# A change to a kernel

A Trainium2 kernel in raw Bass. Each change is traced through the code before it is run; then its result is given, and at the end why.

## The inputs

From the reference program:

~~~python
D_MODEL = 1024
BATCH = 1
SEQ = 1024
DEPTH = 1
DEC_BATCH = 8
DEC_SEQ = 8
PAST_LEN = 512
PAGE_SIZE = 128
DA_HEADS = 4
DA_HD = 64
DA_VD = 2 * DA_HD
DA_WIDTH = DA_HEADS * DA_VD
DA_QK = DA_HEADS * 2 * DA_HD
RW_HEADS = 8
RW_HD = 64
RW_WIDTH = RW_HEADS * RW_HD
RW_W_RANK = 64
RW_A_RANK = 64
RW_G_RANK = 128
RW_PROJ = 3 * RW_WIDTH + RW_W_RANK + RW_A_RANK + RW_G_RANK
RW_GN_EPS = 64e-5
MIX_WIDTH = DA_WIDTH + RW_WIDTH
IN_PROJ = 2 * DA_QK + DA_WIDTH + RW_PROJ
PEER_HEADS = 8
PEER_NKEYS = 128
PEER_EXPERTS = PEER_NKEYS * PEER_NKEYS
PEER_KD = 128
PEER_TOPK = 16
PEER_CHUNK = 128
ROPE_THETA = 10000.0
Q_BLOCK = 128
NORM_EPS = 1e-6
NEG_INF = -1e30
kernel_name = 'hybrid_diffattn_rwkv7_peer_step'
~~~

The reference program's inputs, by name, type and shape:

~~~text
x_prompt: float32 [1, 1024, 1024]
x_sample: float32 [8, 8, 1024]
cache_k: float32 [1, 40, 128, 4, 128]
cache_v: float32 [1, 40, 128, 4, 128]
state_wkv: float32 [1, 8, 8, 64, 64]
state_shift: float32 [1, 8, 1792]
page_table: int32 [8, 4]
attn_norm: float32 [1, 1024]
w_in: float32 [1, 1024, 3328]
w_out: float32 [1, 1024, 1024]
da_lambda_q1: float32 [1, 64]
da_lambda_k1: float32 [1, 64]
da_lambda_q2: float32 [1, 64]
da_lambda_k2: float32 [1, 64]
da_subln: float32 [1, 128]
rw_mu: float32 [1, 1792]
rw_w0: float32 [1, 512]
rw_w_up: float32 [1, 64, 512]
rw_a0: float32 [1, 512]
rw_a_up: float32 [1, 64, 512]
rw_g_up: float32 [1, 128, 512]
rw_k_k: float32 [1, 512]
rw_k_a: float32 [1, 512]
rw_r_k: float32 [1, 8, 64]
rw_ln_w: float32 [1, 512]
rw_ln_b: float32 [1, 512]
ffn_norm: float32 [1, 1024]
peer_wq: float32 [1, 1024, 2048]
peer_sub_keys: float32 [1, 8, 2, 128, 128]
peer_u: float32 [1, 16384, 1024]
peer_v: float32 [1, 16384, 1024]
final_norm: float32 [1024]
~~~

## The kernel

This version passes the check below. Parts that the changes do not touch are left out, as marked.

~~~python
from contextlib import ExitStack
import numpy as np
import concourse.bass as bass
from concourse import mybir
F32 = mybir.dt.float32
U32 = mybir.dt.uint32
I32 = mybir.dt.int32
ALU = mybir.AluOpType
ACT = mybir.ActivationFunctionType
AX_X = mybir.AxisListType.X
P = 128
D = 1024
KD = D // P
SEQ = 1024
PT = SEQ // P
NT = PT + 1
ROWS = NT * P
SB, ST = 8, 8
SROWS = SB * ST
PAST = 512
PAGE = 128
NPAGE = PAST // PAGE
H = 4
HD = 64
VD = 128
QK = H * 2 * HD
RH = 8
RD = 64
RW = RH * RD
RP = 3 * RW + 64 + 64 + 128
IN = 2 * QK + H * VD + RP
CH = 64
# ... lines 33 to 36 left out
PH = 8
# ... lines 38 to 41 left out
    def __init__(self, eng, sem, start=0, carrier=None, first=0):
        self.eng, self.sem, self.n, self.carrier = eng, sem, start + first, carrier
# ... lines 44 to 49 left out
class Mem:
    def __init__(self, nc, ctx, tag):
        self.nc, self.ctx, self.tag, self.sems = nc, ctx, tag, []
    def sb(self, name, shape, dt=F32):
        return self.ctx.enter_context(self.nc.sbuf_tensor(f"{self.tag}_{name}", shape, dt))
    def ps(self, name, shape, dt=F32):
        return self.ctx.enter_context(self.nc.psum_tensor(f"{self.tag}_{name}", shape, dt))
    def sem(self, name, from_zero=False):
        sem = self.nc.alloc_semaphore(f"{self.tag}_{name}")
        if not from_zero:
            self.sems.append(sem)
        return sem
    def prime(self):
        engines = (self.nc.sync, self.nc.gpsimd, self.nc.tensor, self.nc.scalar, self.nc.vector)
        for n, s in enumerate(self.sems):
            engines[n % 5].sem_inc(s, ONE)
        self.nc.all_engine_barrier()
def carry(eng, carrier):
    eng.sem_inc(carrier, 1)
def rows(t, n=P):
    return bass.ds(t * P, n)
# ... lines 71 to 78 left out
LAST = NT - 1
NBUF = 9
NZ = 4
QW = 2 * NK
NJ = P // 8
# ... lines 84 to 86 left out
NPAIR = RH // 2
# ... lines 88 to 90 left out
IG = 512
NG = (IN + IG - 1) // IG
NQ, NV = 2 * QK // IG, (2 * QK + H * VD) // IG
CW = 2 * QW
# ... lines 95 to 109 stand in the diff
        order += [("T", c, 0), ("T", c, 1), ("R", c - 1, 0), ("R", c - 1, 1)]
# ... lines 111 to 120 stand in the diff
IP_STEPS = len(IP) + 3
IP_FIRST = IP.index(("fold", 0, 0))
# ... lines 123 to 132 stand in the diff
DURING = tuple((("tm", t + 2), ("at", t + 2), ("op", t + 2)) for t in range(LAST - 1))
COST = {"gap": 3.0, "tm": 1.9, "at": 1.3, "op": 2.2, "topk": 1.8}
# ... lines 135 to 139 left out
SB_STEPS = 6
SB_LEAD = 10
SB_LONG = 12
# ... lines 143 to 165 left out
def merged(streams):
# ... lines 167 to 169 left out
    order = []
# ... lines 171 to 175 left out
def pulls():
    plan = []
    for t, items in enumerate(DURING):
# ... lines 179 to 186 left out
        if i != len(costs):
            raise ValueError("steps are left over")
    return plan + [0] * (LAST * PER - len(plan))
# ... lines 190 to 199 stand in the diff
    return tuple(order), tuple(before)
def peer(nc, T):
    slots = [(t, j, h) for t in range(NT) for j in range(NJ if t < LAST else NJ // 2) for h in range(PH)]
    TOTAL = len(slots)
    loads = [("w_in", n) for n in range(NG)] + [("peer_wq", n) for n in range(NC)]
    loads += [("w_in", n) for _ in PASSES[1:] for n in range(NG)]
    plan = pulls()
# ... lines 207 to 215 stand in the diff
        first = TOPK_FROM if t < LAST - 1 else TOPK_FROM_LAST
        n = TOPK_TO - first
        return min(max(k + 1 - first, 0), n) * TOPK_STEPS // n - min(max(k - first, 0), n) * TOPK_STEPS // n
    def run(slot, stage):
# ... lines 220 to 240 left out
        if next(front, "end") != "end":
            raise ValueError("steps are left over")
    def load_of(g):
        t, n = UNITS[g]
# ... lines 245 to 251 stand in the diff
        eng.wait_ge(ip["copied"], copied_of(units))
# ... lines 253 to 259 stand in the diff
    def last_of(load):
        return max(g for g in range(NU) if load_of(g) == load)
    def last_unit(t):
        return UNITS.index((t, NG - 1))
    def rotated_of(units):
# ... lines 265 to 270 stand in the diff
    kept_rows = nc.dram_tensor("scratch_kept_rows", (ROWS, RP), F32, kind="Internal").ap()
    moved_rows = nc.dram_tensor("scratch_moved_rows", (1 + ROWS, RP), F32, kind="Internal").ap()
    moved_shift = nc.dram_tensor("scratch_moved_shift", (SB, RP), F32, kind="Internal").ap()
    wk_rows = nc.dram_tensor("scratch_wk_rows", (NC, P, 4, KD * NK), F32, kind="Internal").ap()
    with ExitStack() as ctx:
        m = Mem(nc, ctx, "pe")
        ident = m.sb("ident", [P, P])
        st = m.sb("st", [P, 24])
# ... lines 279 to 282 left out
        by8 = m.sb("by8", [P, NJ])
        lane = m.sb("lane", [P, 8])
        mod32 = m.sb("mod32", [P, 4, 32])
        pick = m.sb("pick", [P, 8, TOPK])
# ... lines 287 to 294 stand in the diff
            top = Mem(nc, early, "pe").sb("top", [P, 2, 2, TOPK])
        partf = m.sb("partf", [P, 2, 2, TOPK])
        with ExitStack() as early:
            topi = Mem(nc, early, "pe").sb("topi", [P, 2, 2, TOPK], U32)
# ... lines 299 to 319 left out
        cum = m.sb("cum", [P, P])
        cum_x = m.sb("cum_x", [P, P])
        tot = m.sb("tot", [P, SB])
        tri = m.sb("tri", [P, 2, CH])
        lev = m.sb("lev", [P, LEVELS, CH])
        state = m.sb("state", [P, NPAIR, RD])
# ... lines 326 to 334 left out
            ip_xT = e.sb("xT", [P, MOST, KD, P])
            ip_o = e.sb("o", [P, 2, 3, IG])
            ip_turn = e.sb("turn", [P, 2, 512])
# ... lines 338 to 340 left out
        buf = [m.sb(f"buf{b}", [P, 2 * D]) for b in range(NBUF)]
        hnR = m.sb("hnR", [P, 2, D])
        hn = m.sb("hn", [P, D])
# ... lines 344 to 348 left out
        y = m.sb("y", [P, 4, QUART])
        mix = m.sb("mix", [P, D])
# ... lines 351 to 360 stand in the diff
            keys = e.sb("keys", [P, PH, 2, NK])
            wqT = e.sb("wqT", [P, 2, D])
            wkc = e.sb("wkc", [P, 2, KD, NK])
        with ExitStack() as early:
            e = Mem(nc, early, "tm")
            big = e.sb("big", [P, NPAIR, SB, CH])
            sstate = e.sb("sstate", [P, NPAIR, SB, RD])
            seq_of = e.sb("seq_of", [P, SB, CH])
            seq_row = e.sb("seq_row", [P, SB])
        with ExitStack() as early:
            e = Mem(nc, early, "at")
            kp = [e.sb(f"kp{i}", [P, NPAGE, QK]) for i in range(2)]
            vp = [e.sb(f"vp{i}", [P, NPAGE, H * VD]) for i in range(2)]
        m.sb("old_keys", [P, 2 * H * SEQ])
        ip_xs = [ip_x[:], kv[:, PT - 1].rearrange("p a b -> p (a b)")]
        with ExitStack() as early:
            e = Mem(nc, early, "tm")
            ps = e.sb("ps", [P, RP])
# ... lines 379 to 395 left out
                R_ = i_.sb("R", [P, W])
# ... lines 397 to 454 left out
        with ExitStack() as early:
            e = Mem(nc, early, "op")
            with ExitStack() as inner:
                op_mT = Mem(nc, inner, "op").sb("mT", [P, KD, P])
            op_hn = e.sb("hn", [P, D])
            op_h = e.sb("h", [P, D])
            with ExitStack() as inner:
# ... lines 462 to 467 stand in the diff
        psO = m.ps("psO", [P, 4, QUART])
        psH = m.ps("psH", [P, 512])
        psW = m.ps("psW", [P, 512])
        B = m.ps("B", [P, 4, 512])
        def sems(tag, names):
            return {n: m.sem(f"{tag}_{n}") for n in names.split()}
        first_in = m.sem("first_in")
        const_in = m.sem("const_in")
# ... lines 476 to 487 stand in the diff
        ip_stored = [m.sem(f"ip_stored{i}") for i in range(2)]
        wk = sems("wk", "keys_in done")
        wk_stored = [m.sem(f"wk_stored{i}") for i in range(2)]
        wk_out = [m.sem(f"wk_out{i}") for i in range(2)]
        s = sems("tm", """act_part dve_part p_in sstate_in lo_turned lora_done cum_done turned copied
            paired masked ml_ready x_done x_copied y_done t_ready sp_ready r_done r_copied sa_done sa_copied yy_done
            st_done state_ready big_ready y_centered y_squared y_sum y_root out_ready state_stored""")
        at = sems("at", """k_in q_in v_in lam_dots lam_exp turned copied scored
            max_ready exp_done A_ready A_turned AT_ready pv_done o_copied o_squared o_sums o_root o_ready
            page_in pidx_ready sconst_in kp_turned kp_copied ATs_done ATs_copied pickw_ready oT_copied""")
        kp_in = [m.sem(f"at_kp_in{i}") for i in range(2)]
        vp_in = [m.sem(f"at_vp_in{i}") for i in range(2)]
# ... lines 500 to 511 left out
        def stored_of(units, i):
            return sum(48 if n >= NV else 16 for _, n in UNITS[i:units:2])
# ... lines 514 to 516 left out
        def _(sp):
            def project_stored(units):
                for i in range(2):
                    sp.wait_ge(ip_stored[i], stored_of(units, i))
# ... lines 521 to 526 left out
            def load_x(t):
                sp.dma_start(ip_xs[t % 2], T["x"][rows(t), :]).then_inc(ip_x_in[t % 2], 16)
            def load_rope(t):
                sp.dma_start(ip_rope[:, t % MOST], T["rope"][rows(t), :, :]).then_inc(ip_rope_in[t % MOST], 16)
# ... lines 531 to 554 left out
            def project(part):
                for i in range(*part):
                    if i == 0:
                        load_x(0)
# ... lines 559 to 567 stand in the diff
                        if kind == "unit" and q_ == 1 and last_of(load_of(g)) == g and load_of(g) + 2 < len(loads):
                            sp.wait_ge(ip["done"], g + 1)
                            load_w(load_of(g) + 2)
                        if kind == "fold" and FOLD[g][0] == "T" and FOLD[g][1] % 4 == 3 and FOLD[g][2] == 1:
                            sp.wait_ge(wk["done"], g + 1)
                            load_w(fold_load(FOLD[g][1]) + 2)
                    if 2 <= i < len(IP) + 2:
                        kind, g, q_ = IP[i - 2]
# ... lines 576 to 582 left out
                        if kind == "turn" and q_ == 1 and g + 2 < NT:
                            sp.wait_ge(ip["summed"], g + 1)
                            load_x(g + 2)
                            if g + 2 < MOST:
# ... lines 587 to 619 stand in the diff
            def mix_in_time(t):
                for k in tm_labels(t):
                    if k == 2:
                        if t:
                            sp.wait_ge(op["scores_done"], NC * t)
                        sp.dma_start(mix[:, 0:QK], T["q"][rows(t), :]).then_inc(at["q_in"], 16)
# ... lines 626 to 632 stand in the diff
                        sp.wait_ge(s["t_ready"], LEVELS * t + (LEVELS if t < LAST else SLEVELS))
                        sp.dma_start(at_k[:], T["k_all"][rows(t), :]).then_inc(at["k_in"], 16)
                    if k == 64 and t == LAST:
                        sp.wait_ge(s["state_ready"], 2 * PT)
                        sp.dma_start(T["wkv_p"], state[:]).then_inc(s["state_stored"], 16)
                        sp.wait_ge(s["state_ready"], 2 * PT + 1)
                        sp.dma_start(T["wkv_s"], sstate[:]).then_inc(s["state_stored"], 16)
# ... lines 640 to 672 left out
            def project_out(t):
# ... lines 674 to 679 left out
                for k in range(OP_STEPS):
                    if k == 0:
# ... lines 682 to 686 left out
                        sp.dma_start(op_h[0:R], T["x"][rows(t, R), :]).then_inc(op["h_in"], 16)
                    if k == 6:
                        sp.wait_ge(op["turned"], 2 * t + 2)
                        sp.dma_start(op_gf[:], T["ffn_norm"].partition_broadcast(P)).then_inc(op["gf_in"], 16)
                    if k == 14:
                        sp.wait_ge(op["summed"], 2 * t + 2)
                        load_wk(0)
                        load_wk(1)
                    if k == 15:
                        sp.wait_ge(op["added"], t + 1)
# ... lines 697 to 729 stand in the diff
                for x in range(4):
# ... lines 731 to 742 left out
            def slot(n):
# ... lines 744 to 750 left out
                    store_y(t - 1)
# ... lines 752 to 758 stand in the diff
            sp.wait_ge(f["y_stored"], 64 * NT)
            sp.wait_ge(s["state_stored"], 32)
        @block.gpsimd
        def _(pool):
# ... lines 763 to 766 left out
            nc.gpsimd.memset(state[:], 0.0).then_inc(set_up, 1)
            nc.gpsimd.memset(wa_0[:], 0.0).then_inc(set_up, 1)
            nc.gpsimd.memset(ones[:], 1.0).then_inc(set_up, 1)
            def constants():
# ... lines 771 to 779 left out
                pool.dma_start(moved_rows[0:1, :], none[:, 0:RP]).then_inc(ip["edge_stored"], 16)
# ... lines 781 to 786 left out
                pool.dma_start(wa_up[64:128, :], T["rw_a_up"]).then_inc(tm_const_in, 16)
# ... lines 788 to 801 stand in the diff
            def project_out(t):
                for _ in range(OP_STEPS):
                    yield
            def attend(t):
# ... lines 806 to 809 left out
                def pages_of(dst, src, sem, b):
                    for n in range(NPAGE):
# ... lines 812 to 823 stand in the diff
                        if k - SB_STEPS * b == 9 and b + 2 < SB:
                            pool.wait_ge(at["kp_turned"], 2 * b + 2)
                            pages_of(kp, "cache_k", kp_in, b + 2)
                        if k - SB_STEPS * b == 17 and b + 2 < SB:
                            pool.wait_ge(at["pv_done"], PT * H + b + 1)
# ... lines 829 to 852 left out
        def _(pe):
            pe.wait_ge(first_in, 16 * FIRST_IN)
            def project(part):
                for i in range(*part):
                    kind, g, q_ = IP[i] if i < len(IP) else ("end", 0, 0)
                    if kind == "turn":
                        pe.wait_ge(ip_x_in[g % 2], 16 * (g // 2 + 1))
                        if g or q_:
                            pe.wait_ge(ip["xT"], 2 * g + q_)
                        for k in range(4 * q_, 4 * q_ + 4):
                            last = nc.tensor.transpose(psW[:, k % 4 * P:(k % 4 + 1) * P], ip_xs[g % 2][:, k * P:(k + 1) * P], ident[:])
                        last.then_inc(ip["turned"], 1)
                    if kind == "unit":
                        t, n = UNITS[g]
# ... lines 867 to 874 stand in the diff
                            elif g > ALONE:
                                evicted(pe, g)
                            elif g >= 3 and UNITS[g - 3][1] < NQ:
                                pe.wait_ge(ip["rotated"], rotated_of(g - 2))
                            elif g >= 3:
                                pe.wait_ge(ip["copied"], copied_of(g - 2))
# ... lines 881 to 884 left out
                        if q_ == 1:
                            last.then_inc(ip["done"], 1)
                    if kind == "fold":
                        fold_keys(g)
                    yield
            def fold_keys(u):
# ... lines 891 to 897 stand in the diff
                if what == "T":
# ... lines 899 to 912 left out
            def from_state(n, pr, cp, bank, smp):
# ... lines 914 to 917 left out
                for i in range(2):
                    hp = slice(64 * i, 64 * i + 64)
                    dst = B[cp, 0, (4 * n + pr) * CH:(4 * n + pr + 1) * CH] if i else B[cp, bank, pr * P:pr * P + CH]
# ... lines 921 to 923 left out
            def mix_in_time(t):
                if t == 0:
                    pe.wait_ge(tm_const_in, 16 * TM_CONSTS_IN)
                for t in (t,):
# ... lines 928 to 930 left out
                    for k in tm_labels(t):
# ... lines 932 to 936 left out
                        if k == 10:
                            pe.wait_ge(s["act_part"], NA * t + LO_COPIED)
                            for n in range(2):
                                half = slice(64 * n, 64 * n + 64)
                                nc.tensor.matmul(B[0:R, 1 + n, :], ones[half, 0:R], wa_0[half, :], start=True, stop=False)
                                nc.tensor.matmul(B[0:R, 1 + n, :], loT[half, 0, 0:R], wa_up[half, :], start=False, stop=True)
                            nc.tensor.matmul(B[0:R, 3, :], loT[:, 1, 0:R], g_up[:], start=True, stop=True
# ... lines 944 to 950 stand in the diff
                            for n in range(NPAIR):
                                last = nc.tensor.matmul(B[:, 1, n * NS:(n + 1) * NS], lw[0:R, n * P:(n + 1) * P],
                                                        tot[0:R, 0:NS], start=True, stop=True)
                            last.then_inc(s["cum_done"], 1)
                        if k in (19, 20):
                            if k == 19:
                                pe.wait_ge(s["dve_part"], ND * t + SCALED)
                                pe.wait_ge(s["act_part"], NA * t + E_READY)
# ... lines 959 to 964 left out
                        if k in (22, 23):
                            n = k - 22
                            pe.wait_ge(s["copied"], 4 * t + 4)
                            for h in range(RH):
                                hp = slice(64 * (h % 2), 64 * (h % 2) + 64)
                                for cc in range(G):
                                    tok = slice(cc * CH, (cc + 1) * CH)
                                    dst = B[cc * CH:(cc + 1) * CH, (1, 2, 3, 0)[2 * n + h % 2], (h // 2) * P:(h // 2 + 1) * P]
# ... lines 973 to 1170 left out
            def project_out(t):
                R = rows_of(t)
                for k in range(OP_STEPS):
# ... lines 1174 to 1180 left out
                    if 6 <= k < 14:
                        half, n0 = (k - 6) // 4, (k - 6) % 4 * 2
                        if n0 == 0:
                            pe.wait_ge(op["copied"], 2 * t + 2)
# ... lines 1185 to 1189 left out
                        if n0 == 6:
                            last.then_inc(op["summed"], 1)
# ... lines 1192 to 1198 stand in the diff
                    if 19 <= k < 19 + 3 * NC and (k - 19) % 3 < 2:
                        n_, q_ = (k - 19) // 3, (k - 19) % 3
                        if q_ == 0:
                            pe.wait_ge(op["hnT"], 2 * t + 2)
                            pe.wait_ge(wk_in[n_ % 2], 16 * (2 * t + n_ // 2 + 1))
# ... lines 1204 to 1209 left out
            def topk(t):
                for k in range(TOPK_STEPS):
# ... lines 1212 to 1222 left out
                    if k == TOPK_STEPS - 2:
                        pe.wait_ge(c["idx_ready"], t + 1)
                        pe.wait_ge(c["gateE_ready"], t + 1)
                        for h in range(PH):
                            last = nc.tensor.matmul(psW[:, PER + h * NJ:PER + (h + 1) * NJ],
                                                    spread[:, h].rearrange("p i k -> p (i k)"), by8[:], start=True, stop=True)
                        last.then_inc(c["gate_turned"], 1)
                    yield
# ... lines 1231 to 1241 stand in the diff
                nc.tensor.matmul(psW[:, 0:4], mod32[:].rearrange("p x r -> p (x r)"), st[:, 4:8],
                                 start=True, stop=True).then_inc(f["y_summed"], 1)
            def v_sum(n):
# ... lines 1245 to 1248 left out
                turn = j % 4
# ... lines 1250 to 1271 left out
        def _(act):
            act.wait_ge(set_up, 7)
            def project(part):
                for i in range(*part):
                    kind, g, q_ = IP[i - 1] if 1 <= i <= len(IP) else ("end", 0, 0)
# ... lines 1277 to 1305 left out
            def mix_in_time(t):
                for t in (t,):
                    R, smp = rows_of(t), int(t == LAST)
                    G = 1 if smp else 2
# ... lines 1310 to 1316 stand in the diff
                                                 scale=0.5).then_inc(s["act_part"], 1)
                            act.wait_ge(s["act_part"], NA * t + LO_TANH)
                            nc.scalar.activation(lo[0:R, 128:256], lo[0:R, 128:256], ACT.Copy, bias=0.5,
                                                 scale=0.5).then_inc(s["act_part"], 1)
                        if k == 7:
                            act.wait_ge(s["dve_part"], ND * t + KK_SCALED)
# ... lines 1323 to 1444 left out
            def project_out(t):
                R = rows_of(t)
                for k in range(OP_STEPS):
# ... lines 1448 to 1466 left out
                    if k >= 21 and k % 3 == 0 and (k - 21) // 3 < NC:
                        n_ = (k - 21) // 3
# ... lines 1469 to 1497 left out
            def root_y(t):
                act.wait_ge(f["y_summed"], t + 1)
# ... lines 1500 to 1506 stand in the diff
                    act.wait_ge(f["gl_ready"], n // PH + 1)
                act.wait_ge(f["gelu_done"], n + 1)
                if n >= NZ:
                    act.wait_ge(f["v_used"], n - NZ + 1)
                nc.scalar.activation(Z[:, n % NZ, 24:32], gl[:, n // PH % 2, h, :], ACT.Copy,
                                     scale=gelu[:, col:col + 1]).then_inc(f["Z_ready"], 1)
# ... lines 1513 to 1537 left out
        def _(dve):
# ... lines 1539 to 1567 left out
                nc.vector.tensor_scalar(rope, rope, ip_r[:, 2, t:t + 1], None, ALU.mult).then_inc(ip["scaled"], 1)
# ... lines 1569 to 1585 left out
            def split(g):
# ... lines 1587 to 1594 left out
            def project(part):
                for i in range(*part):
                    if 1 <= i <= len(IP):
                        kind, g, q_ = IP[i - 1]
# ... lines 1599 to 1604 left out
                        if kind == "fold" and FOLD[g][2] == 1:
                            fold_keys(g)
                    if 2 <= i < len(IP) + 2:
                        kind, g, q_ = IP[i - 2]
                        if kind == "turn" and q_ == 1:
                            scale_rope(g)
                    if i == IP_FIRST:
                        dve.wait_ge(ip["mu_in"], 32)
                        nc.vector.tensor_tensor(p[0:SB, :], p[0:SB, :], mu[0:SB, :], ALU.mult).then_inc(ip["shifted"], 1)
                        constants()
                    yield
            def fold_keys(u):
                what, c_, _ = FOLD[u]
                dve.wait_ge(wk["done"], u + 1)
# ... lines 1619 to 1628 left out
            def mix_in_time(t):
                if t == 0:
                    dve.wait_ge(tm_const_in, 16 * TM_CONSTS_IN)
                for t in (t,):
# ... lines 1633 to 1641 left out
                    for k in tm_labels(t):
                        if k == 3:
                            if t in (0, LAST):
# ... lines 1645 to 1654 stand in the diff
                        if k == 8:
                            dve.wait_ge(s["act_part"], NA * t + KK_SQUARED)
                            nc.vector.reduce_sum(hs[0:R, 0, :], heads(e_in[0:R]), axis=AX_X).then_inc(s["dve_part"], 1)
                        if k == 10:
                            dve.wait_ge(s["act_part"], NA * t + KK_ROOT)
# ... lines 1660 to 1678 left out
                            nc.vector.tensor_tensor(kq[0:R], kk[0:R], e_bef[0:R], ALU.mult).then_inc(s["dve_part"], 1)
# ... lines 1680 to 1815 left out
                            nc.vector.tensor_copy(kv[:, t, 0, :], B[:, 0, :]).then_inc(at["copied"], 1)
# ... lines 1817 to 1855 left out
            def attend_sample():
                for k in range(SB_LEAD):
                    if k == 4:
# ... lines 1859 to 1861 left out
                        nc.vector.tensor_scalar(pidx[:], pagef[:], float(PAGE), prow[:, 0:1], ALU.mult,
                                                ALU.add).then_inc(at["pidx_ready"], 1)
                        chain(nc.vector.scalar_tensor_tensor(coefl[:], coef[:, 1:2], lam[:, 3:4], coef[:, 0:1], ALU.mult,
                                                                ALU.add))
                        chain(nc.vector.memset(QB[:], 0.0))
                    if k == 5:
# ... lines 1868 to 1876 stand in the diff
                                part_ = slice(cc * HD, (cc + 1) * HD)
                                last = nc.vector.tensor_scalar(
# ... lines 1879 to 1884 stand in the diff
                            dve.wait_ge(at["scored"], 2 * PT * H + b + 1)
                            chain(nc.vector.tensor_tensor(B[:, 3, 0:ST], B[:, 3, 0:ST], new_mask[:], ALU.add))
# ... lines 1887 to 1890 left out
                        if kb == 7:
                            dve.wait_ge(at["exp_done"], 2 * PT * H + b + 1)
# ... lines 1893 to 1907 left out
            def project_out(t):
                R = rows_of(t)
                for k in range(OP_STEPS):
                    if k == 14:
                        dve.wait_ge(op["summed"], 2 * t + 2)
                        dve.wait_ge(op["h_in"], 16 * (t + 1))
                        nc.vector.tensor_tensor(op_h[0:R], op_h[0:R], B[0:R, 2:4, :].rearrange("p b n -> p (b n)"),
                                                ALU.add).then_inc(op["added"], 1)
                    if k == 16:
# ... lines 1917 to 1923 stand in the diff
                R = rows_of(t)
# ... lines 1925 to 2031 left out
            def slot(n):
# ... lines 2033 to 2038 left out
                if t and n == begin(t) + SUM_LAG - 1:
# ... lines 2040 to 2046 stand in the diff
                    norm_y(t - 1)
# ... lines 2048 to 2123 left out
    T, arrays = {}, {}
    for name, v in a.items():
        arrays[f"in_{name}"] = v
        T[name] = nc.dram_tensor(f"in_{name}", v.shape, mybir.dt.from_np(v.dtype), kind="ExternalInput").ap()
    for name, shape in OUTS.items():
        T[name] = nc.dram_tensor(f"out_{name}", shape, F32, kind="ExternalOutput").ap()
    for name, shape in SCRATCH.items():
        T[name] = nc.dram_tensor(f"scratch_{name}", shape, F32, kind="Internal").ap()
# ... lines 2132 to 2135 left out
    state = ws.reshape(2, RD, RH // 2, SB, RD).transpose(3, 2, 0, 4, 1).reshape(1, SB, RH, RD, RD)
# ... lines 2137 to 2142 left out
~~~

## The check

Each version is built for the chip and then run in the instruction-level simulator with its race detector on. The run must end, and the outputs must be finite and agree with the reference within bounds. A version can fail by a data race, a semaphore race, a deadlock, NaN or inf, wrong values, a read of memory that it has not written, or a refusal by the build. The simulator fills memory that was never written with NaN and refuses most reads of bytes that still belong to an earlier tile.

## Change 1, to the kernel above

~~~diff
--- before.py
+++ after.py
@@ -95,15 +95,15 @@
 NC = PH * QW // CW
 MOST = 4
 NU = NG * NT
-PASSES = ((0,), (1, 2, 3, 4), (5, 6, 7, 8))
+PASSES = ((0, 1), (2, 3, 4, 5), (6, 7, 8))
+N0 = NG * len(PASSES[0])
 UNITS = tuple((t, n) for tiles in PASSES for n in range(NG) for t in tiles)
+SHIFT_AT = UNITS.index((PASSES[1][0], NV))
 def turns_after(g):
-    t, n = UNITS[g]
-    if g < NG - 1:
-        return [(g // 2 + 1, g % 2)]
-    early = {(1, 0): [(4, 0)], (2, 0): [(4, 1)], (1, NG - 1): [(5, 0)], (2, NG - 1): [(5, 1), (6, 0)],
-             (3, NG - 1): [(6, 1)], (5, 0): [(7, 0), (7, 1)], (6, 0): [(8, 0), (8, 1)]}
-    return early.get((t, n), [])
+    after = {(0, 1): [(2, 0)], (1, 1): [(2, 1)], (0, 3): [(3, 0)], (1, 3): [(3, 1)],
+             (1, NG - 1): [(4, 0), (4, 1), (5, 0), (5, 1)], (2, NG - 1): [(6, 0)], (3, NG - 1): [(6, 1), (7, 0)],
+             (4, NG - 1): [(7, 1)], (6, 0): [(8, 0), (8, 1)]}
+    return after.get(UNITS[g], [])
 def fold_order():
     order = [("T", 0, 0), ("T", 0, 1)]
     for c in range(1, 2 * PH):
@@ -111,10 +111,10 @@
     return tuple(order + [("R", 2 * PH - 1, 0), ("R", 2 * PH - 1, 1)])
 FOLD = fold_order()
 def projection_steps():
-    steps = [("turn", 0, 0), ("turn", 0, 1)]
+    steps = [("turn", t, half) for t in PASSES[0] for half in range(2)]
     for g in range(NU):
         steps += [("unit", g, 0), ("unit", g, 1)] + [("turn", t, half) for t, half in turns_after(g)]
-        if g == NG - 1:
+        if g == N0 - 1:
             steps += [("fold", u, 0) for u in range(len(FOLD))]
     return tuple(steps)
 IP = projection_steps()
@@ -123,10 +123,9 @@
 IP_COST = {"unit": 3.4, "turn": 1.0, "fold": 1.0, "end": 0.5}
 def ip_cost(i):
     return IP_COST[IP[i][0] if i < len(IP) else "end"]
-IP_HALF = IP.index(("unit", 5 * NG + 2, 0))
+IP_HALF = IP.index(("unit", N0 + 2 * NG - 1, 0))
 ALONE = NU
-EXTRA = 2
-EXTRA_UNTIL = (2 * 128 - 16, 4 * 128 - 16)
+HELD = 5
 FILL = (((("ip", (0, IP_FIRST)),),),
         ((("ip", (IP_FIRST, IP_HALF)),), (("gap", 4), ("tm", 0), ("at", 0), ("op", 0))),
         ((("ip", (IP_HALF, IP_STEPS)),), (("tm", 1), ("at", 1), ("op", 1)), (("topk", 0),)))
@@ -190,10 +189,9 @@
 def rows_of(t):
     return P if t < LAST else SROWS
 def buffer_order(total):
-    last, order, before = [-1] * (NBUF + EXTRA), [], []
+    last, order, before = [-1] * (NBUF), [], []
     for n in range(total):
-        free = [NBUF + i for i in range(EXTRA) if n < EXTRA_UNTIL[i]] + list(range(NBUF))
-        b = min(free, key=lambda i: last[i])
+        b = min(range(NBUF), key=lambda i: last[i])
         order.append(b)
         before.append(last[b])
         last[b] = n
@@ -207,9 +205,9 @@
     home, before = buffer_order(TOTAL)
     uses = [home[:n + 1].count(home[n]) for n in range(TOTAL)]
     FIRST_IN, CONSTS_IN, TM_CONSTS_IN = 2, 7, 15
-    NA, ND = 9, 4
+    NA, ND = 9, 3
     LO_TANH, LO_READY, KK_SQUARED, LO_COPIED, KK_ROOT, G_COPIED, ZA_TANH, LW_READY, E_READY = range(1, 1 + NA)
-    MIXED, KK_SCALED, KK_SUM, SCALED = range(1, 1 + ND)
+    KK_SCALED, KK_SUM, SCALED = range(1, 1 + ND)
     def begin(t):
         return min(t * PER, TOTAL)
     def topk_pulls(t, k):
@@ -245,7 +243,7 @@
         i = next(i for i, tiles in enumerate(PASSES) if t in tiles)
         return NG * i + n + (NC if i else 0)
     def bank_of(g):
-        return (g if g < NG else g + len(FOLD)) % 3
+        return (g if g < N0 else g + len(FOLD)) % 3
     def evicted(eng, units):
         if rotated_of(units):
             eng.wait_ge(ip["rotated"], rotated_of(units))
@@ -253,7 +251,7 @@
     def fold_load(c_):
         return NG + c_ // 4
     def fold_bank(u):
-        return (NG + u) % 3
+        return (N0 + u) % 3
     def fold_evicted(u):
         half = FOLD[u][2]
         return half, sum(1 for v_ in FOLD[:u + 1] if v_[2] == half)
@@ -265,6 +263,10 @@
         return sum(1 for _, n in UNITS[:units] if n < NQ)
     def copied_of(units):
         return sum(1 for _, n in UNITS[:units] if n >= NQ)
+    def added_of(units):
+        return 16 * sum(1 if t < LAST else 2 for t, n in UNITS[:units] if n >= NV)
+    def mixed_of(t):
+        return added_of(last_unit(t) + 1)
     def cols_of(n):
         return min(IG, IN - n * IG)
     hn_rows = nc.dram_tensor("scratch_hn_rows", (ROWS, D), F32, kind="Internal").ap()
@@ -287,8 +289,8 @@
         gl = m.sb("gl", [P, 2, PH, 8])
         gateT = m.sb("gateT", [P, 2, PH, NJ])
         idx = m.sb("idx", [P, 2, PH * NJ], U32)
-        dot = m.sb("dot", [P, NBUF + EXTRA])
-        gelu = m.sb("gelu", [P, NBUF + EXTRA])
+        dot = m.sb("dot", [P, NBUF])
+        gelu = m.sb("gelu", [P, NBUF])
         Z = m.sb("Z", [P, NZ, 56])
         scores = m.sb("scores", [P, PH, QW])
         with ExitStack() as early:
@@ -351,10 +353,6 @@
         with ExitStack() as early:
             e = Mem(nc, early, "at")
             kv = e.sb("kv", [P, PT, 2, H * P])
-        with ExitStack() as early:
-            e = Mem(nc, early, "pe")
-            e.sb("hold_kv", [P, 4 * D])
-            buf += [e.sb(f"buf{NBUF + i}", [P, 2 * D]) for i in range(EXTRA)]
         with ExitStack() as early:
             e = Mem(nc, early, "wk")
             e.sb("hold_kv", [P, D])
@@ -462,6 +460,11 @@
                 w_out = Mem(nc, inner, "op").sb("w", [P, KD, D])
             wkr = e.sb("wkr", [P, 2, 4, KD, NK])
         op_gf = mix
+        held = [hn[:]] + [kv[:, t].rearrange("p a b -> p (a b)") for t in (4, 6, 7)] + [hn[:]]
+        def hn_of(t):
+            return held[t] if t < HELD else hn[:]
+        def normed(t):
+            return held[t] if t < HELD else op_hn[:]
         m.sb("work_part", [P, 10 * D])
         with ExitStack() as early:
             ipB = Mem(nc, early, "ip").ps("B", [P, 3, 512])
@@ -476,12 +479,12 @@
         tm_const_in = m.sem("tm_const_in")
         set_up = m.sem("set_up")
         dve_chain = m.sem("dve_chain")
-        gathered = [m.sem(f"gathered{b}") for b in range(NBUF + EXTRA)]
+        gathered = [m.sem(f"gathered{b}") for b in range(NBUF)]
         f = sems("fg", """hn_in y_in gy_in pick_ready hnR_done hnR_ready gl_ready dotted gelu_done Z_ready v_used out_taken
             y_squared y_summed y_root y_ready y_stored""")
         c = sems("tk", """sc_read best_read below_ready exp_done idxE_ready idx_turned idx_ready gateE_ready gate_turned
             gate_ready""")
-        ip = sems("ip", "summed squared scaled turned xT done rotated copied split mu_in shifted edge_stored")
+        ip = sems("ip", "summed squared scaled turned xT done rotated copied split mu_in shifted edge_stored mixed")
         ip_rope_in = [m.sem(f"ip_rope_in{i}") for i in range(MOST)]
         ip_w_in = [m.sem(f"ip_w_in{i}") for i in range(2)]
         ip_x_in = [m.sem(f"ip_x_in{i}") for i in range(2)]
@@ -559,9 +562,9 @@
                         for dst, name in ((ident, "ident"), (ip_g, "attn_norm")):
                             sp.dma_start(dst[:], T[name]).then_inc(first_in, 16)
                         load_w(0)
+                        load_x(1)
+                        load_rope(0)
                         load_w(1)
-                        load_rope(0)
-                        load_x(1)
                         load_rope(1)
                     if 1 <= i <= len(IP):
                         kind, g, q_ = IP[i - 1]
@@ -587,33 +590,19 @@
                                 load_rope(g + 2)
                     if i == IP_FIRST + 2:
                         sp.wait_ge(at["lam_dots"], 1)
-                        sp.wait_ge(ip["edge_stored"], 32)
                         load_p(0)
                     yield
             def fold_stored():
                 for i in range(2):
                     sp.wait_ge(wk_stored[i], 16 * PH)
-            def load_kept(t):
-                project_stored(last_unit(t) + 1)
-                sp.dma_start(p[:], kept_rows[rows(t), :]).then_inc(s["p_in"], 16)
-            def load_moved(t):
-                project_stored(last_unit(t) + 1)
-                sp.dma_start(ps[:], moved_rows[t * P:t * P + P, :]).then_inc(s["p_in"], 16)
             def load_p(t):
                 R = rows_of(t)
-                if t < LAST:
-                    load_moved(t)
-                    load_kept(t)
-                else:
-                    project_stored(last_unit(t) + 1)
-                    sp.dma_start(p[0:R], kept_rows[SEQ:SEQ + R, :]).then_inc(s["p_in"], 16)
-                    for b in range(SB):
-                        sp.dma_start(ps[b * ST + 1:(b + 1) * ST, :],
-                                     moved_rows[1 + SEQ + b * ST:SEQ + (b + 1) * ST, :]).then_inc(s["p_in"], 16)
-                    sp.dma_start(ps[0:R:ST, :], moved_shift).then_inc(s["p_in"], 16)
-                    for dst, n in ((sstate, "state"), (seq_of, "seq_of"), (seq_row, "seq_row"), (cum, "cum_s"), (tot, "tot_s"),
-                                   (tri, "tri_s")):
-                        sp.dma_start(dst[:], T[n]).then_inc(s["sstate_in"], 16)
+                sp.wait_ge(ip["mixed"], mixed_of(t))
+                sp.dma_start(ps[0:R], kept_rows[rows(t, R), :]).then_inc(s["p_in"], 16)
+            def load_sample_consts():
+                for dst, n in ((sstate, "state"), (seq_of, "seq_of"), (seq_row, "seq_row"), (cum, "cum_s"), (tot, "tot_s"),
+                               (tri, "tri_s")):
+                    sp.dma_start(dst[:], T[n]).then_inc(s["sstate_in"], 16)
             def load_w_out(part):
                 k = (slice(1, 6), slice(6, 8), slice(0, 1))[part]
                 sp.dma_start(w_out[:, k], T["w_out"].rearrange("(k p) n -> p k n", p=P)[:, k]).then_inc(w_out_in[part], 16)
@@ -626,7 +615,7 @@
                         if t == 1:
                             fold_stored()
                         if t in (4, 6):
-                            sp.wait_ge(f["v_used"], 1 + max(n for n in range(TOTAL) if home[n] == NBUF + t // 2 - 2))
+                            sp.wait_ge(f["hnR_done"], 2 * NJ * (t - 2))
                         if t < LAST:
                             sp.dma_start(kv[:, t, 1, :], T["v_all"][rows(t), :]).then_inc(at["v_in"], 16)
                     if k == 50:
@@ -697,33 +686,28 @@
                         sp.dma_start(T["h"][rows(t, R), :], op_h[0:R]).then_inc(op["h_stored"], 16)
                     if k == 17:
                         sp.wait_ge(op["hn_ready"], t + 1)
-                        sp.dma_start(hn_rows[rows(t, R), :], op_hn[0:R]).then_inc(op["hn_stored"], 16)
+                        if t >= HELD:
+                            sp.dma_start(hn_rows[rows(t, R), :], op_hn[0:R]).then_inc(op["hn_stored"], 16)
                     if k in (21, 24):
                         sp.wait_ge(op["scores_done"], NC * t + (k - 18) // 3)
                         load_wk((k - 21) // 3 + 2)
                     if k == 25 and t < LAST:
                         sp.wait_ge(op["hn_turned"], 2 * t + 2)
                         sp.wait_ge(op["h_stored"], 16 * (t + 1))
-                        sp.wait_ge(op["hn_stored"], 16 * (t + 1))
-                        if t + 1 < LAST:
-                            load_moved(t + 1)
-                    if k == 29 and t < LAST:
+                        if t >= HELD:
+                            sp.wait_ge(op["hn_stored"], 16 * (t - HELD + 1))
+                        load_p(t + 1)
+                    if k == 29 and t + 1 == LAST:
                         sp.wait_ge(op["scores_done"], NC * t + NC - 1)
-                        if t + 1 < LAST:
-                            load_kept(t + 1)
-                        else:
-                            load_p(t + 1)
+                        load_sample_consts()
                     yield
             def topk(t):
                 for k in range(TOPK_STEPS):
-                    if t == 0 and k == 2:
-                        load_hn(0)
                     yield
             def load_hn(t):
                 R = rows_of(t)
-                sp.wait_ge(op["hn_stored"], 16 * (t + 1))
-                if t:
-                    sp.wait_ge(f["hnR_done"], 2 * NJ * t)
+                sp.wait_ge(op["hn_stored"], 16 * (t - HELD + 1))
+                sp.wait_ge(f["hnR_done"], 2 * NJ * t)
                 sp.dma_start(hn[0:R, :], hn_rows[rows(t, R), :]).then_inc(f["hn_in"], 16)
             def load_gy(t):
                 sp.wait_ge(c["gate_turned"], t + 1)
@@ -752,7 +736,7 @@
                 if t and k == 32:
                     sp.wait_ge(f["y_stored"], 64 * t)
                     load_y(t)
-                if t < LAST and k == 118:
+                if HELD <= t + 1 <= LAST and k == 118:
                     load_hn(t + 1)
             run(slot, {"ip": project, "tm": mix_in_time, "at": attend, "op": project_out, "topk": topk})
             store_y(LAST)
@@ -788,14 +772,38 @@
                 pool.dma_start(g_up[:], T["rw_g_up"]).then_inc(tm_const_in, 16)
                 for dst, n in ((eye[:], "eye"), (cum[:], "cum_p"), (tot[:, 0:4], "tot_p"), (tri[:], "tri_p"), (lev[:], "levels")):
                     pool.dma_start(dst, T[n]).then_inc(tm_const_in, 16)
-                pool.wait_ge(ip["shifted"], 1)
-                pool.dma_start(moved_shift, p[0:SB, :]).then_inc(ip["edge_stored"], 16)
             def project(part):
                 for i in range(*part):
                     if i == 0:
                         pool.wait_ge(set_up, 7)
                         constants()
-                    yield
+                    if 2 <= i < len(IP) + 2:
+                        kind, g, q_ = IP[i - 2]
+                        if kind == "unit" and q_ == 1 and UNITS[g][1] >= NV:
+                            add_moved(g)
+                    yield
+            def add_moved(g):
+                t, n = UNITS[g]
+                cols = slice((n - NV) * IG, (n - NV) * IG + cols_of(n))
+                for i in range(2):
+                    pool.wait_ge(ip_stored[i], stored_of(g + 1, i))
+                if t == 0:
+                    pool.wait_ge(ip["edge_stored"], 16)
+                if g == SHIFT_AT:
+                    pool.wait_ge(ip["shifted"], 1)
+                    pool.dma_start(moved_shift, p[0:SB, :]).then_inc(ip["edge_stored"], 16)
+                if t == LAST:
+                    pool.wait_ge(ip["edge_stored"], 32)
+                if added_of(g):
+                    pool.wait_ge(ip["mixed"], added_of(g))
+                if t < LAST:
+                    pool.dma_start(kept_rows[rows(t), cols], moved_rows[t * P:(t + 1) * P, cols], accum_op=ALU.add
+                                   ).then_inc(ip["mixed"], 16)
+                    return
+                kept = kept_rows[rows(LAST, SROWS), cols].rearrange("(b s) n -> b s n", s=ST)
+                moved = moved_rows[1 + SEQ:1 + SEQ + SROWS, cols].rearrange("(b s) n -> b s n", s=ST)
+                pool.dma_start(kept[:, 1:ST, :], moved[:, 0:ST - 1, :], accum_op=ALU.add).then_inc(ip["mixed"], 16)
+                pool.dma_start(kept[:, 0, :], moved_shift[:, cols], accum_op=ALU.add).then_inc(ip["mixed"], 16)
             def mix_in_time(t):
                 for _ in tm_labels(t):
                     yield
@@ -812,12 +820,16 @@
                         pool.indirect_dma_start(dst[b % 2][:, n, :], None, T[src], bass.IndirectOffsetOnAxis(
                             ap=pidx[:, b * NPAGE + n:b * NPAGE + n + 1], axis=0)).then_inc(sem[b % 2], 16)
                 for k in range(SB_LEAD):
-                    if k == SB_LEAD - 1:
+                    if k == SB_LEAD - 4:
                         pool.wait_ge(at["pidx_ready"], 1)
                         pool.wait_ge(s["state_stored"], 32)
-                        for b in range(2):
-                            pages_of(kp, "cache_k", kp_in, b)
-                            pages_of(vp, "cache_v", vp_in, b)
+                        pages_of(kp, "cache_k", kp_in, 0)
+                    if k == SB_LEAD - 3:
+                        pages_of(vp, "cache_v", vp_in, 0)
+                    if k == SB_LEAD - 2:
+                        pages_of(kp, "cache_k", kp_in, 1)
+                    if k == SB_LEAD - 1:
+                        pages_of(vp, "cache_v", vp_in, 1)
                     yield
                 for k in range(SB_STEPS * (SB - 1) + SB_LONG):
                     for b in range(SB):
@@ -867,8 +879,8 @@
                         load = load_of(g)
                         if q_ == 0:
                             pe.wait_ge(ip["xT"], 2 * t + 2)
-                            if NG <= g < NG + 3:
-                                half, n_ = fold_evicted(len(FOLD) + g - NG - 3)
+                            if N0 <= g < N0 + 3:
+                                half, n_ = fold_evicted(len(FOLD) + g - N0 - 3)
                                 pe.wait_ge(wk_out[half], n_)
                             elif g == ALONE:
                                 pe.wait_ge(c["gate_ready"], 1)
@@ -891,7 +903,7 @@
                 what, c_, half = FOLD[u]
                 h, cc, load = c_ // 2, c_ % 2, fold_load(c_)
                 if u < 3:
-                    pe.wait_ge(ip["copied"], copied_of(NG + u - 2))
+                    pe.wait_ge(ip["copied"], copied_of(N0 + u - 2))
                 else:
                     i, n = fold_evicted(u - 3)
                     pe.wait_ge(wk_out[i], n)
@@ -944,7 +956,7 @@
                                              ).then_inc(s["lora_done"], 1)
                         if k == 14:
                             pe.wait_ge(s["act_part"], NA * t + LW_READY)
-                            pe.wait_ge(s["dve_part"], ND * t + MIXED)
+                            pe.wait_ge(s["p_in"], 16 * (t + 1))
                             nc.tensor.matmul(B[0:R, 0, :], cum[0:R, 0:R], lw[0:R, :], start=True, stop=True)
                             nc.tensor.matmul(B[0:R, 2, :], cum_x[0:R, 0:R], lw[0:R, :], start=True, stop=True)
                             NS = SB if smp else 4
@@ -1192,7 +1204,7 @@
                     if k == 17:
                         pe.wait_ge(op["hn_ready"], t + 1)
                         for n in range(KD):
-                            last = nc.tensor.transpose(B[:, n // 4, n % 4 * P:n % 4 * P + R], op_hn[0:R, n * P:(n + 1) * P],
+                            last = nc.tensor.transpose(B[:, n // 4, n % 4 * P:n % 4 * P + R], normed(t)[0:R, n * P:(n + 1) * P],
                                                        ident[0:R, 0:R])
                             if n % 4 == 3:
                                 last.then_inc(op["hn_turned"], 1)
@@ -1231,11 +1243,14 @@
             def repeat_hn(g_, half):
                 t, j, _ = slots[g_ * PH]
                 if half == 0:
-                    pe.wait_ge(f["hn_in"], 16 * (t + 1))
+                    if t < HELD:
+                        pe.wait_ge(op["hn_ready"], t + 1)
+                    else:
+                        pe.wait_ge(f["hn_in"], 16 * (t - HELD + 1))
                     pe.wait_ge(f["pick_ready"], g_ + 1)
                 pe.wait_ge(f["hnR_ready"], 2 * g_ + half)
                 nc.tensor.matmul(psH[:], pick[:].rearrange("p i k -> p (i k)"),
-                                 hn[:, half * 512:(half + 1) * 512], start=True, stop=True).then_inc(f["hnR_done"], 1)
+                                 hn_of(t)[:, half * 512:(half + 1) * 512], start=True, stop=True).then_inc(f["hnR_done"], 1)
             def sum_y(t):
                 pe.wait_ge(f["y_squared"], 4 * (t + 1))
                 pe.wait_ge(c["gate_ready"], min(t + 2, NT))
@@ -1310,7 +1325,7 @@
                     NL = SLEVELS if smp else LEVELS
                     for k in tm_labels(t):
                         if k == 6:
-                            act.wait_ge(s["dve_part"], ND * t + MIXED)
+                            act.wait_ge(s["p_in"], 16 * (t + 1))
                             nc.scalar.activation(lo[0:R, 0:64], ps[0:R, 3 * W:3 * W + 64], ACT.Tanh)
                             nc.scalar.activation(lo[0:R, 64:128], ps[0:R, 3 * W + 64:3 * W + 128], ACT.Copy)
                             nc.scalar.activation(lo[0:R, 128:256], ps[0:R, 3 * W + 128:3 * W + 256], ACT.Tanh,
@@ -1500,7 +1515,7 @@
                 nc.scalar.activation(st[:, 8:12], psW[:, 0:4], ACT.Sqrt, bias=eps[:, 0:1],
                                      scale=1.0 / D).then_inc(f["y_root"], 1)
             def gate(n):
-                col, h = n % (NBUF + EXTRA), slots[n][2]
+                col, h = n % (NBUF), slots[n][2]
                 act.wait_ge(f["dotted"], n + 1)
                 nc.scalar.activation(gelu[:, col:col + 1], dot[:, col:col + 1], ACT.Gelu_apprx_tanh).then_inc(f["gelu_done"], 1)
                 if h == 0:
@@ -1645,10 +1660,8 @@
                                 if smp:
                                     dve.wait_ge(s["sstate_in"], 96)
                                 chain(nc.vector.tensor_tensor(cum_x[:], cum[:], ident[:], ALU.subtract))
-                            dve.wait_ge(s["p_in"], 32 + 32 * t if t < LAST else 32 * PT + 160)
-                            nc.vector.tensor_tensor(ps[0:R], ps[0:R], p[0:R], ALU.add).then_inc(s["dve_part"], 1)
                         if k == 6:
-                            dve.wait_ge(s["dve_part"], ND * t + MIXED)
+                            dve.wait_ge(s["p_in"], 16 * (t + 1))
                             if t:
                                 dve.wait_ge(op["scores_done"], NC * t)
                             nc.vector.tensor_tensor(kk[0:R], ps[0:R, W:2 * W], vec["k_k"][0:R], ALU.mult).then_inc(s["dve_part"], 1)
@@ -1868,9 +1881,7 @@
                         dve.wait_ge(at["turned"], 2 * LAST + 1)
                         nc.vector.tensor_copy(knT[:], B[:, 0, :].rearrange("p (h t) -> p h t", h=H)[:, :, 0:SROWS]
                                               ).then_inc(at["copied"], 1)
-                    yield
-                for k in range(SB_STEPS * (SB - 1) + SB_LONG):
-                    if k == 0:
+                    if k == 7:
                         dve.wait_ge(at["turned"], 2 * NT)
                         for cc in range(2):
                             for h in range(H):
@@ -1879,6 +1890,8 @@
                                     QB[part_, :, h, cc, :], B[part_, 1, h * P:h * P + SROWS].rearrange("p (b t) -> p b t", t=ST),
                                     HD ** -0.5, None, ALU.mult)
                         last.then_inc(at["copied"], 1)
+                    yield
+                for k in range(SB_STEPS * (SB - 1) + SB_LONG):
                     for b in range(SB):
                         kb = k - SB_STEPS * b
                         if kb == 5:
@@ -1917,7 +1930,9 @@
                         dve.wait_ge(op["root"], t + 1)
                         dve.wait_ge(op["gf_in"], 16 * (t + 1))
                         chain(nc.vector.reciprocal(st[0:R, 18:19], st[0:R, 17:18]))
-                        nc.vector.scalar_tensor_tensor(op_hn[0:R], op_h[0:R], st[0:R, 18:19], op_gf[0:R], ALU.mult,
+                        if t == HELD - 1:
+                            dve.wait_ge(f["hnR_done"], 2 * NJ)
+                        nc.vector.scalar_tensor_tensor(normed(t)[0:R], op_h[0:R], st[0:R, 18:19], op_gf[0:R], ALU.mult,
                                                        ALU.mult).then_inc(op["hn_ready"], 1)
                     yield
             def topk(t):
@@ -2040,7 +2055,7 @@
                     take_out(t - 1)
                 dve.wait_ge(gathered[b], 16 * uses[n])
                 nc.vector.tensor_tensor_reduce(buf[b][:, 0:D], buf[b][:, 0:D], hnR[:, n // PH % 2, :], 1.0, 0.0, ALU.mult,
-                                               ALU.add, dot[:, n % (NBUF + EXTRA):n % (NBUF + EXTRA) + 1]).then_inc(f["dotted"], 1)
+                                               ALU.add, dot[:, n % (NBUF):n % (NBUF) + 1]).then_inc(f["dotted"], 1)
                 if h == 6 and n - h + PH < TOTAL:
                     spread_gate(n // PH + 1)
                 if t and n == begin(t) + 14:
~~~

### Trace

1. Hunks in order.
 - `PASSES` (0,1),(2..5),(6..8), `N0`, `SHIFT_AT`, `turns_after`: order of turns, `xT` slots.
 - `projection_steps`, `IP_HALF`: folds after unit N0-1, new split of `FILL`.
 - `EXTRA` removed: `buf`, `dot`, `gelu`, `gathered` shrink to `NBUF`.
 - `ND` 4 to 3, `MIXED` gone: `dve_part` values.
 - `bank_of`, `fold_bank`, fold waits: PSUM banks shifted to N0.
 - `added_of`, `mixed_of`, sem `mixed`.
 - `held`, `hn_of`, `normed`: `hn` and `kv[:, 4/6/7]` hold normed rows for t < 5.
 - SP: `load_p` loads only `ps`; the wait on `edge_stored` 32 before `load_p(0)` goes; sample constants split off.
 - Pool: `moved_shift` store leaves `constants` for `add_moved`; accumulating DMAs into `kept_rows`.
 - Pool and DVE: page gathers and the `QB` copy move earlier.
 - PE, ACT and DVE: waits on `MIXED` become `p_in`; `hn_in` counts from HELD.

2. Numbers: IN = 3328, NG = 7, NU = 63, N0 = 14, NV = 3, NC = 4. Turns: `xT` has 4 slots. Tiles 4 and 5 turn after unit 13, the last of tiles 0 and 1. Tile 6 (slot 2) turns after (2,6), tile 7 (slot 3) starts after (3,6), and tile 8 (slot 0) turns after (6,0), when tile 4 is finished. Each precedes its first unit. Banks run 0..13, then 14+u, then g+len(FOLD): continuous mod 3. Closed.

3. Held rows. Tile 1 lives in `kv[:, 4]`. `at(4)` refills it behind `sp.wait_ge(f["hnR_done"], 2 * NJ * (t - 2))` = 64, which is tiles 0 and 1 at 32 each. For t = 6 the value is 128, so tiles 2 and 3 are done and `kv` 6 and 7 are free. Tile 4 rewrites `hn` behind `hnR_done` 32, which is tile 0. `load_hn(5)` waits for `hn_stored` 16 and `hnR_done` 160; `hn_in` is then 16. `kv[:, 7]` also serves as `ip_xs[1]`, but `op(3)` runs in `DURING`, after the projection. `kv[:, 4]` lies in the fold's `wqT`; `fold_stored()` in tile 1 precedes `v_in` and so `op(1)`. Closed.

4. Does dropping `MIXED` lose the order of `cum_x` before PE at k = 14? PE still waits `LW_READY` from ACT. ACT has by then passed `KK_SCALED` at its k = 7, and DVE increments that after its chained `cum_x` write and after `sstate_in` 96. Closed by `act.wait_ge(s["dve_part"], ND * t + KK_SCALED)`.

5. Accumulating DMAs. They are issued from GpSimd, which the Trainium skill requires for accumulation, and it warns that another write to the same bytes in between is lost. Each issue first waits both `ip_stored` counts through unit g, then `mixed` >= `added_of(g)`. For tile LAST the two DMAs cover disjoint rows (s >= 1 and s = 0), and the next unit waits for both. Row t*P of `moved_rows` comes from tile t-1, stored earlier. `ip_stored` is double-buffered through the two `ip_o` slots. Since the last unit's add waits for all earlier stores, `mixed_of(t)` also covers the q, k and v stores that `project_stored` used to cover. Closed.

6. Could SP block itself in `load_p`? `load_p(0)` and `load_p(1)` need only pass 0, whose stores precede SP's step IP_FIRST+2. `load_p(2)`, at k = 25 of `op(1)`, needs unit 38, which is 11 units past the start of the last projection part; `tm(1)` and `at(1)` precede that point in the other stream. The merge rule is left out, but the costs leave wide room. No fault shown.

7. The `moved_shift` source. `p[0:SB]` is scaled by DVE at `i == IP_FIRST` and read by `pool.dma_start(moved_shift, p[0:SB, :])`. Formerly SP waited `ip["edge_stored"], 32` before the first load of tile work. Now the read occurs at `g == SHIFT_AT`. `UNITS.index((2, 3))` = 14 + 3*4 + 0 = 26. IP_HALF is the index of unit 14 + 14 - 1 = 27. `turns_after(26)` is empty, so the second half of unit 26 sits at IP_HALF-1. Pool handles item `IP[i - 2]`, so `add_moved(26)` is at i = IP_HALF+1. That is in `FILL[2]`, after the whole of `FILL[1]` with `tm(0)`, `at(0)` and `op(0)`. Do the bytes of `p` survive `op(0)`?

8. The line that allocates `p` is left out, so its place must come from printed waits. The tm block and the op block start at the same place, since each is an `early` stack before `work_part`. In floats, `ps` is 0..1791; `op_hn` 0..1023 and `op_h` 1024..2047; `w_out` and then `wkr` 2048..10239, ending exactly at `work_part`, 10 * D. The old code loaded `ps` at k = 25, once `op_hn` and `op_h` were free. It loaded `p` only at k = 29, after `op["scores_done"], NC * t + NC - 1`, meaning chunks 0 to 2 had been read. Chunk 2 uses `wkr` half 0 and chunk 3 is still in half 1. That wait fits a `p` lying over half 0, or over `op_h` plus half 0. `p` was also dead after the old add, so nothing had reason to spare it.

9. Follow the read with that placement. In `op(0)` SP loads `w_out` and `wkr` chunks 0 and 2 into that range, all in `FILL[1]`. Nothing printed makes those loads wait for `edge_stored`: its remaining waits are Pool's own, `t == 0` for 16 and `t == LAST` for 32. The reverse direction is no help. Pool's read waits for unit 26's store, which SP issues in `FILL[2]`, after it issued `load_wk(0)`. So the read comes after the overwrite of `p`, and `moved_shift` takes projection weights in place of the shifted rows.

10. Is every conflicting pair ordered? `load_wk(0)` is complete before SP passes `scores_done` at k = 21. `load_wk(2)` is issued at k = 21, and SP's wait at k = 29 now exists only for `t + 1 == LAST`, but SP's wait for `scores_done` at k = 2 of `tm(1)` covers that load. In the other direction, `op(1)`'s `w_out` load writes the range again. SP's next wait that implies the Pool read is over is `mixed_of(2)` at k = 25 of `op(1)`, after those loads. Issue from different queues gives no order; the Trainium skill says only a completion semaphore orders DMAs. These loads and Pool's read are SBUF accesses that nothing orders.

11. Remaining places. The page gathers keep `pidx_ready` and `state_stored` 32 ahead of the first one, and Pool's order holds the rest. The `QB` copy at k = 7 waits `turned` 2*NT; PE's step for that transpose is left out, so nothing is concluded. `load_p(8)` at k = 25 writes only `ps`, with `op_hn` and `op_h` released by `hn_turned`, `h_stored` and `hn_stored` (16*3 for t = 7). `load_sample_consts` keeps the old k = 29 wait.

12. Weighing. The late `moved_shift` read is the one fault found. `p` is read a whole fill stage after its old guard, from space that `op(0)` reuses, and the later loads of `w_out` and `wkr` are unordered with it. The race detector should report that before any comparison; without it, the sample rows' shift would hold wrong values. The reservation is that the allocation of `p` is inferred from the old waits. The forecast is a data race on the bytes of `p`.

Verdict before the run: it fails with a data race (chance of passing: 24 in 100).

### Result

The version failed with a data race.

~~~text
RaceCondition: Single-core race (core 0)
READ(tm_p) without proper synchronization with prior op WRITE(tm_lo) which is Activation instruction #120, but this READ is only synchronized with Activation instructions through #119. The current op is SDMA packets on SWDGE queue 0 (qPoolDynamic) engines 0,1,2,3,4,5,6,7 (#34 on engine 0).
Prior Instruction I-19390 : ACT Activation wait:S[pe_tm_p_in]>=32 out=[dt.float32@tm_lo_set:[[256, 128], [1, 64]]] in=[dt.float32@tm_ps_set+1536:[[1792, 128], [1, 64]], 0, 1, 0] func=ActivationFunctionType.Tanh 
Current Instruction I-973 :  PL DMACopy wait:S[pe_ip_shifted]>=1 out=[dt.float32@scratch_moved_shift_set:[[1792, 8], [1, 1792]]] in=[dt.float32@tm_p_set:[[1792, 8], [1, 1792]]] queue=qPoolDynamic mode=Copy oob_is_err=True cce_op=AluOpType.bypass single_packet=False ant_dge_precooked=False  update:S[pe_ip_edge_stored]+=16
~~~

## Trying a fix

Step 7 found it: the current READ(tm_p) is Pool's late `moved_shift` store. The prior write is ACT's `Tanh` into `lo` in tile 1, as its wait 16 * (1 + 1) = 32 shows. The read is ordered only through ACT's #119, not #120, so `lo` shares bytes with `p`.

~~~diff
--- before.py
+++ after.py
@@ -99,5 +99,4 @@
 N0 = NG * len(PASSES[0])
 UNITS = tuple((t, n) for tiles in PASSES for n in range(NG) for t in tiles)
-SHIFT_AT = UNITS.index((PASSES[1][0], NV))
 def turns_after(g):
     after = {(0, 1): [(2, 0)], (1, 1): [(2, 1)], (0, 3): [(3, 0)], (1, 3): [(3, 1)],
@@ -591,4 +590,5 @@
                     if i == IP_FIRST + 2:
                         sp.wait_ge(at["lam_dots"], 1)
+                        sp.wait_ge(ip["edge_stored"], 32)
                         load_p(0)
                     yield
@@ -778,4 +778,7 @@
                         pool.wait_ge(set_up, 7)
                         constants()
+                    if i == IP_FIRST:
+                        pool.wait_ge(ip["shifted"], 1)
+                        pool.dma_start(moved_shift, p[0:SB, :]).then_inc(ip["edge_stored"], 16)
                     if 2 <= i < len(IP) + 2:
                         kind, g, q_ = IP[i - 2]
@@ -790,7 +793,4 @@
                 if t == 0:
                     pool.wait_ge(ip["edge_stored"], 16)
-                if g == SHIFT_AT:
-                    pool.wait_ge(ip["shifted"], 1)
-                    pool.dma_start(moved_shift, p[0:SB, :]).then_inc(ip["edge_stored"], 16)
                 if t == LAST:
                     pool.wait_ge(ip["edge_stored"], 32)
~~~

Pool stores `p` at `IP_FIRST`, and SP waits for 32 before `load_p(0)`, so every `lo` write behind `p_in` follows the read. The adds of tile 0, with their waits for 16, precede the second increment, which keeps the shared count clean. DVE signals `shifted` without needing an add, so no deadlock is seen. The remaining risk is a later fault in the moved gathers, the held rows or the sample tile, which the stopped run never reached. Chance of passing: 72 in 100.

The patched version passed the check.

The pass confirms the cure: the read of `p` is again complete before `load_p(0)` is issued. It was not run on a chip, and the pass does not show which other tensors share bytes with `p`. The patch gives up only the late place of the `moved_shift` store and SP's freedom to issue `load_p(0)` before it. The accumulating DMAs, held rows and new passes stay. No printed line shows another place to mend.

## Why change 1 failed

The rule comes from the message: a DMA read of a buffer and an engine's write of a tensor that shares its bytes must be ordered; here the read needs the old bytes of `p`, so it must be complete before the write. Before the change, SP's wait for `edge_stored` 32 ahead of `load_p(0)` held back `p_in` and, through `MIXED`, ACT's write of `lo`. Now the load behind tile 1's `p_in` waits, of Pool's counts, only for `mixed_of(1)`, which ends with unit 13, while the read of `p` comes at unit 26.

A chip would be harmed (not run): tile 0's `lo` writes come before #120 in ACT's queue, and the message orders the read after ACT's instructions through #119, so `moved_shift` would take overwritten bytes even without the overlap with tile 1.

The trace in hindsight. Step 7 decided it, and its unit numbers recount correctly. Step 3 places the wait for 64 and the refill of `kv[:, 4]` in `at(4)`, but the printed wait and load of `v_all` stand in SP's `mix_in_time`; its counts hold.

The partner named in steps 9, 10 and 12 was the `w_out` and `wkr` loads, while the message names a write inside the `tm` block, which the trace never considered. Step 8 placed `p` by inference, as its allocation is left out; overlap with the op block remains unconfirmed, and so does step 9's "projection weights". Step 6 left the merge rule open, and step 11 left PE's `turned` step open. The patched version keeps both pieces of code and passes, which settles them for the simulator only.

To carry over. When a DMA read of a buffer is moved later, or the wait that covered it is dropped, list every tensor that reuses those bytes, including those of the same phase, and check that each writer that must follow the read is still ordered after its completion, directly or through other waits.
